# A change to a kernel

A Trainium2 kernel in Tile. Each change is traced through the code before it is run; then its result is given, and at the end why.

## The inputs

From the reference program:

~~~python
D_MODEL = 2048
BATCH = 1
SEQ = 256
DEPTH = 1
N_META = 16
GDN_HEADS = 16
GDN_DK = 128
GDN_DV = 128
CONV_K = 4
CHUNK = 64
FOX_HEADS = 16
FOX_DH = 128
Q_BLOCK = 128
D_FF = 4 * D_MODEL
NORM_EPS = 1e-6
GDN_QK = GDN_HEADS * GDN_DK
GDN_V = GDN_HEADS * GDN_DV
GDN_CONV_DIM = 2 * GDN_QK + GDN_V
FOX_W = FOX_HEADS * FOX_DH
IN_SPLITS = (GDN_CONV_DIM, GDN_V, GDN_HEADS, GDN_HEADS, 3 * FOX_W, FOX_HEADS, D_MODEL, D_MODEL)
N_IN = sum(IN_SPLITS)
IN_SPLIT_IDX = tuple(int(i) for i in np.cumsum(IN_SPLITS)[:-1])
kernel_name = "gdn_fox_gated_hybrid_block"
_drawn_inputs = setup_inputs
def setup_inputs(seed: int = 0) -> dict:
    key = jax.random.key(seed)
    ks = jax.random.split(key, 20)
    f32 = jnp.float32
    nrm = lambda k, shape, scale: jax.random.normal(k, shape, f32) * scale
    gain = lambda k, shape: 1.0 + 0.02 * jax.random.normal(k, shape, f32)
    x = nrm(ks[0], (BATCH, SEQ, D_MODEL), 1.0)
    meta_tokens = nrm(ks[1], (N_META, D_MODEL), 1.0)
    mix_norm_g = gain(ks[2], (DEPTH, D_MODEL))
    w_in = nrm(ks[3], (DEPTH, D_MODEL, N_IN), D_MODEL ** -0.5)
    conv_w = nrm(ks[4], (DEPTH, CONV_K, GDN_CONV_DIM), CONV_K ** -0.5)
    a_log = jnp.log(jax.random.uniform(ks[5], (DEPTH, GDN_HEADS), f32, 1.0, 16.0))
    dt = jnp.exp(jax.random.uniform(ks[6], (DEPTH, GDN_HEADS), f32, math.log(1e-3), math.log(1e-1)))
    dt_bias = dt + jnp.log(-jnp.expm1(-dt))
    gdn_norm_g = gain(ks[7], (DEPTH, GDN_DV))
    w_o_gdn = nrm(ks[8], (DEPTH, GDN_V, D_MODEL), GDN_V ** -0.5)
    fox_q_norm_g = gain(ks[9], (DEPTH, FOX_DH))
    fox_k_norm_g = gain(ks[10], (DEPTH, FOX_DH))
    fox_f_bias = jax.random.uniform(ks[11], (DEPTH, FOX_HEADS), f32, 3.0, 6.0)
    w_o_fox = nrm(ks[12], (DEPTH, FOX_W, D_MODEL), FOX_W ** -0.5)
    w_out = nrm(ks[13], (DEPTH, D_MODEL, D_MODEL), D_MODEL ** -0.5)
    mlp_norm_g = gain(ks[14], (DEPTH, D_MODEL))
    w_up = nrm(ks[15], (DEPTH, D_MODEL, D_FF), D_MODEL ** -0.5)
    w_down = nrm(ks[16], (DEPTH, D_FF, D_MODEL), D_FF ** -0.5)
    final_norm_g = gain(ks[17], (D_MODEL,))
    return {"x": x, "meta_tokens": meta_tokens, "mix_norm_g": mix_norm_g, "w_in": w_in,
            "conv_w": conv_w, "a_log": a_log, "dt_bias": dt_bias, "gdn_norm_g": gdn_norm_g,
            "w_o_gdn": w_o_gdn, "fox_q_norm_g": fox_q_norm_g, "fox_k_norm_g": fox_k_norm_g,
            "fox_f_bias": fox_f_bias, "w_o_fox": w_o_fox, "w_out": w_out, "mlp_norm_g": mlp_norm_g,
            "w_up": w_up, "w_down": w_down, "final_norm_g": final_norm_g}
def setup_inputs(seed=0):
    import zlib
    import numpy as np
    out = dict(_drawn_inputs(seed))
    spreads = {}
    factors = {'mix_norm_g': 4.657,
     'gdn_norm_g': 8.0,
     'fox_q_norm_g': 8.0,
     'fox_k_norm_g': 8.0,
     'mlp_norm_g': 12.695,
     'final_norm_g': 7.906}
    for name, (base, spread) in spreads.items():
        noise = np.random.default_rng([zlib.crc32(name.encode()), seed]).standard_normal(out[name].shape)
        drawn = base * np.exp(spread * noise) if base else spread * noise
        out[name] = __import__('jax').numpy.asarray(drawn.astype(out[name].dtype))
    for name, factor in factors.items():
        out[name] = (out[name] * factor).astype(out[name].dtype)
    return out
~~~

## The kernel

This version passes the check below. Parts that the changes do not touch are left out, as marked.

~~~python
from contextlib import ExitStack
import concourse.bass as bass
import concourse.tile as tile
from concourse import mybir
from concourse.masks import make_identity
from concourse._compat import with_exitstack
F32 = mybir.dt.float32
F32R = mybir.dt.float32r
BF16 = mybir.dt.bfloat16
AF = mybir.ActivationFunctionType
ALU = mybir.AluOpType
AX = mybir.AxisListType
P = 128
D = 2048
KT = D // P
NM = 16
T = NM + 256
H = 16
DFF = 4 * D
EPS = 1e-6
NEG = -1e30
LAST = 8
TMP_BUFS = {"t128": 10, "t272": 10, "t512": 4}
C_Q, C_K, C_V, C_Z = 0, 2048, 4096, 6144
C_B, C_FQ, C_FK, C_FV, C_F = 8192, 8224, 10272, 12320, 14368
C_GA, C_GB = 14384, 16432
@with_exitstack
def hybrid_block(ctx: ExitStack, tc: tile.TileContext, x, meta_tokens, mix_norm_g, w_in, conv_w, a_log,
# ... lines 29 to 39 left out
    const = ctx.enter_context(tc.tile_pool(name="const", bufs=1))
    big = ctx.enter_context(tc.tile_pool(name="big", bufs=6))
    heads = ctx.enter_context(tc.tile_pool(name="heads", bufs=16))
    tmp = ctx.enter_context(tc.tile_pool(name="tmp", bufs=1, reuse_waits="tile"))
    wraw = ctx.enter_context(tc.tile_pool(name="wraw", bufs=3))
    wspl = ctx.enter_context(tc.tile_pool(name="wspl", bufs=3))
    dram = ctx.enter_context(tc.tile_pool(name="dram", bufs=1, space=bass.MemoryType.DRAM))
    psA = ctx.enter_context(tc.tile_pool(name="psA", bufs=4, space=bass.MemoryType.PSUM))
    psS = ctx.enter_context(tc.tile_pool(name="psS", bufs=4, space=bass.MemoryType.PSUM))
    def tt(shape, name, dtype=F32):
        n = 1
        for d in shape[1:]:
            n *= d
        for size, tag in ((128, "t128"), (272, "t272"), (512, "t512")):
            if n <= size:
                return tmp.tile(shape, dtype, name=name, tag=tag, bufs=TMP_BUFS[tag])
        raise ValueError(n)
    def big_tile(shape, name, dtype=F32):
        return big.tile(shape, dtype, name=name, tag="big")
    def head_tile(name, dtype=F32):
        return heads.tile([P, 256], dtype, name=name, tag="head")
    def ps_tile():
        return psS.tile([P, 512], F32, name="ps", tag="ps")
    def acc_tile():
        return psA.tile([P, 512], F32, name="acc", tag="acc")
    act, dve, pe, pool = nc.scalar, nc.vector, nc.tensor, nc.gpsimd
    def acopy(out, in_, scale=1.0):
        act.activation(out=out, in_=in_, func=AF.Copy, scale=scale)
    def f(ap):
        return ap.bitcast(F32)
    tasks = []
    done = set()
    def pump():
        for g in list(tasks):
            try:
                next(g)
            except StopIteration:
                tasks.remove(g)
    def drain():
        while tasks:
            pump()
    def until(*names):
        while not all(n in done for n in names):
            yield
    def pause(n):
        for _ in range(n):
            yield
    def split(raw, nk, ncol):
        wh = wspl.tile([P, nk, ncol], F32R, name="wh", tag="wh")
        wl = wspl.tile([P, nk, ncol], F32R, name="wl", tag="wl")
        with tc.high_priority():
            acopy(wh, raw)
            dve.tensor_tensor(out=wl, in0=raw, in1=f(wh), op=ALU.subtract)
        return wh, wl
    ahead = []
    def load(wv, c0, ncol, k, per):
        raw = wraw.tile([P, per, ncol], F32, name="raw", tag="raw")
        nc.sync.dma_start(out=raw, in_=wv[:, k:k + per, c0:c0 + ncol])
        return raw
    def stream(w, c0, ncol, nkt, k0=0):
        per = 2048 // ncol
        wv = w.rearrange("(kt p) n -> p kt n", p=P)
        for a in range(0, nkt, per):
            raw = ahead.pop(0) if ahead else load(wv, c0, ncol, k0 + a, per)
            half = per // 2
            for b in range(2):
                wh, wl = split(raw[:, b * half:(b + 1) * half, :], half, ncol)
                for i in range(half):
                    yield a + b * half + i, wh[:, i, :], wl[:, i, :]
    def part(m, kt, i, n0, n1):
        return m[kt // 8][:, kt % 8, i, n0:n1]
    def gemm_ws(w, c0, m, n0, n1):
        n = n1 - n0
        accs = [acc_tile(), acc_tile()]
        for kt, wh, wl in stream(w, c0, 256, KT):
            for c in range(2):
                s = slice(c * P, (c + 1) * P)
                o = accs[c][:, 0:n]
                if n <= 256:
                    pe.matmul(accs[c][:, 0:2 * n].rearrange("p (a n) -> p a n", a=2), wh[:, s],
                              m[kt // 8][:, kt % 8, :, n0:n1], start=(kt == 0), stop=False)
                else:
                    pe.matmul(o, wh[:, s], part(m, kt, 0, n0, n1), start=(kt == 0), stop=False)
                    pe.matmul(o, wh[:, s], part(m, kt, 1, n0, n1), start=False, stop=False)
# ... lines 124 to 126 left out
    def sum_parts(dst, acc):
        acopy(dst, acc[:, 256:512])
        dve.tensor_tensor(out=dst, in0=acc[:, 0:256], in1=dst, op=ALU.add)
    def gemm_ts(w, c0, lh, ll, nkt, k0=0, last=0, finish=None):
        accs = [acc_tile(), acc_tile()]
        def step(kt, wh, wl, t):
            a, b = lh(kt, t), ll(kt, t)
            pe.matmul(accs[t], a, wh, start=(kt == 0), stop=False)
            pe.matmul(accs[t], a, wl, start=False, stop=False)
            pe.matmul(accs[t], b, wh, start=False, stop=(kt == nkt - 1))
        for kt, wh, wl in stream(w, c0, 512, nkt, k0):
            for t in range(1 if kt >= nkt - last else 2):
                step(kt, wh, wl, t)
            pump()
        if last:
            finish(0, accs[0])
            for kt, wh, wl in stream(w, c0, 512, last, k0 + nkt - last):
                step(kt + nkt - last, wh, wl, 1)
            finish(1, accs[1])
        return accs
    rs = const.tile([P, 3], F32, name="rs")
    dve.memset(rs, 1.0)
    nh = const.tile([P, 48], F32, name="nh")
    dve.memset(nh, -0.5)
    ph = const.tile([P, 48], F32, name="ph")
    dve.memset(ph, 0.5)
    ones = const.tile([P, P], F32, name="ones")
    dve.memset(ones, 1.0)
    ident = const.tile([P, P], F32, name="ident")
    make_identity(nc, ident)
    pa = tt([16, P], "pa")
    X = big_tile([P, 2, D], "X")
    Xm = big_tile([NM, D], "Xm")
    with tc.high_priority():
# ... lines 161 to 163 left out
        for i in range(4):
            s = slice(i * 512, (i + 1) * 512)
            for t in range(2):
                nc.sync.dma_start(out=X[:, t, s], in_=xf[t * P:(t + 1) * P, s])
            if i % 2 == 0:
                ahead.append(wraw.tile([P, 8, 256], F32, name="raw", tag="raw"))
# ... lines 170 to 176 left out
    ut = const.tile([P, P], F32, name="ut")
    pool.affine_select(out=ut, in_=ones, compare_op=ALU.is_ge, fill=0.0, base=0,
                       pattern=[[1, P]], channel_multiplier=-1)
    identb = const.tile([P, P], BF16, name="identb")
    dve.tensor_copy(out=identb, in_=ident)
    mask_up = const.tile([P, P], F32, name="mask_up")
    dve.tensor_scalar(out=mask_up, in0=ut, scalar1=-1.0, scalar2=-NEG, op0=ALU.add, op1=ALU.mult)
    maskb = const.tile([P, P], BF16, name="maskb")
# ... lines 185 to 187 left out
    def powc(out, in_, e):
        pool.tensor_tensor(out=out, in0=in_, in1=e, op=ALU.pow)
    pT = const.tile([P, 35], F32, name="pT")
    gqk = const.tile([P, 1], F32, name="gqk")
    ps = acc_tile()
    pe.transpose(out=ps[:, 0:16], in_=pa, identity=ident[:16, :16])
    dve.tensor_copy(out=pT[:, 0:16], in_=ps[:, 0:16])
    rp = const.tile([P, 3, 4], F32, name="rp")
    dve.memset(rp, 1.0)
    es = const.tile([P, 3], F32, name="es")
    RU = const.tile([P, T], F32, name="RU")
    def token_row(dst, cols):
        ps = ps_tile()
        n = 0
        for c, r in cols:
            rb = tt([P, P], "rb")
            dve.tensor_scalar(out=rb[:r], in0=ones[:r], scalar1=c, scalar2=None, op0=ALU.mult)
            pe.transpose(out=ps[:, n:n + r], in_=rb[:r], identity=ident[:r, :r])
            n += r
        acopy(dst, ps[:, 0:n])
    def row_scales():
        for i in range(4):
            q = slice(i * 512, (i + 1) * 512)
            act.activation(out=tt([NM, 512], "sq"), in_=Xm[:, q], func=AF.Square, accum_out=rp[:NM, 0, i:i + 1])
            act.activation(out=tt([P, 512], "sq"), in_=X[:, 0, q], func=AF.Square, accum_out=rp[:, 1, i:i + 1])
# ... lines 213 to 216 left out
        dve.tensor_scalar(out=rs, in0=rs, scalar1=1.0 / D, scalar2=EPS, op0=ALU.mult, op1=ALU.add)
        dve.tensor_scalar(out=es, in0=rs, scalar1=EPS, scalar2=None, op0=ALU.mult)
        powc(rs, rs, nh[:, 0:3])
        yield
        token_row(RU, [(rs[:NM, 0:1], NM), (rs[:, 1:2], P), (rs[:, 2:3], P)])
        ps = ps_tile()
# ... lines 223 to 226 left out
    def prepare_u():
        for kt in range(KT):
            s = slice(kt * P, (kt + 1) * P)
            ps = ps_tile()
            pe.transpose(out=ps[:, 0:NM], in_=Xm[:, s], identity=ident[:NM, :NM])
# ... lines 232 to 234 left out
            with tc.high_priority():
                acopy(part(u, kt, 0, 0, T), ps[:, 0:T], scale=g)
                dve.scalar_tensor_tensor(out=part(u, kt, 1, 0, T), in0=ps[:, 0:T], scalar=g,
                                         in1=f(part(u, kt, 0, 0, T)), op0=ALU.mult, op1=ALU.subtract)
# ... lines 239 to 243 left out
    cwT = const.tile([P, 4, 48], F32, name="cwT")
    bc = const.tile([P, 3, H], F32, name="bc")
    sm = const
    def small_columns():
        rawS = wraw.tile([P, KT, 48], F32, name="rawS", tag="raw")
# ... lines 249 to 257 left out
        nc.sync.dma_start(out=bc[:, 2, :], in_=fox_f_bias.partition_broadcast(P))
        yield from pause(6)
        wh, wl = split(rawS, KT, 48)
        acc = acc_tile()
# ... lines 262 to 274 left out
    gt = sm.tile([P, 3, 48], F32, name="gt")
    beta = sm.tile([P, 3, H], F32, name="beta")
    vv = sm.tile([P, 3, 32], F32, name="vv")
    ea = sm.tile([P, H], F32, name="ea")
    e1 = sm.tile([P, 3, 32], F32, name="e1")
    e2 = sm.tile([P, 3, 32], F32, name="e2")
    e3 = sm.tile([P, 3, 32], F32, name="e3")
    gl = sm.tile([P, 3, 32], F32, name="gl")
    G = sm.tile([P, 3, 32], F32, name="G")
    Gl = sm.tile([P, 2, H], F32, name="Gl")
    eGl = sm.tile([P, 2, H], F32, name="eGl")
    kds = sm.tile([P, 2, H], F32, name="kds")
    eG = sm.tile([P, 2, H], F32, name="eG")
    neG = sm.tile([P, 2, H], F32, name="neG")
    DTm = const.tile([NM, H, NM], F32, name="DTm")
    DT = big_tile([P, 2, H, P], "DT")
    def decay(dst, gcol, n):
        np_, nh_ = dst.partition_size(), dst.shape[1]
        if n == NM:
            dve.tensor_tensor(out=dst, in0=dst, op=ALU.subtract,
                              in1=gcol.rearrange("p (h o) -> p h o", o=1).broadcast_to([np_, nh_, n]))
            dve.tensor_tensor(out=dst, in0=dst, op=ALU.add,
                              in1=mask_up[:np_, 0:n].rearrange("p (o i) -> p o i", o=1).broadcast_to([np_, nh_, n]))
        for h in range(nh_ if n > NM else 0):
            dve.scalar_tensor_tensor(out=dst[:, h, :], in0=dst[:, h, :], scalar=gcol[:, h:h + 1],
                                     in1=mask_up[:np_, 0:n], op0=ALU.subtract, op1=ALU.add)
        act.activation(out=dst, in_=dst, func=AF.Exp)
    dG = dram.tile([32, T], F32, name="dG")
    def gates(acc):
# ... lines 304 to 306 left out
        ps = ps_tile()
# ... lines 308 to 311 left out
        dve.memset(gt, 0.0)
        dve.tensor_scalar(out=gt[:NM, 0, :], in0=ps[:NM, 0:48], scalar1=rs[:NM, 0:1], scalar2=None, op0=ALU.mult)
        dve.tensor_tensor(out=gt[:, 1:3, :], in0=ps[:, 48:144].rearrange("p (t c) -> p t c", t=2),
                          in1=rs[:, 1:3].rearrange("p (t o) -> p t o", o=1).broadcast_to([P, 2, 48]), op=ALU.mult)
        act.activation(out=beta, in_=gt[:, :, 0:H], func=AF.Sigmoid)
        dve.tensor_tensor(out=vv[:, :, 0:H], in0=gt[:, :, H:2 * H], in1=bc[:, 1:2, :].broadcast_to([P, 3, H]), op=ALU.add)
        dve.tensor_tensor(out=vv[:, :, H:32], in0=gt[:, :, 32:48], in1=bc[:, 2:3, :].broadcast_to([P, 3, H]), op=ALU.add)
        dve.tensor_scalar(out=vv[:, :, H:32], in0=vv[:, :, H:32], scalar1=-1.0, scalar2=None, op0=ALU.mult)
        dve.scalar_tensor_tensor(out=e1, in0=vv, scalar=-1.0, in1=vv, op0=ALU.mult, op1=ALU.min)
        act.activation(out=e1, in_=e1, func=AF.Exp)
        act.activation(out=ea, in_=bc[:, 0, :], func=AF.Exp)
        yield
        dve.tensor_scalar(out=e2, in0=e1, scalar1=1.0, scalar2=None, op0=ALU.add)
        act.activation(out=e3, in_=e2, func=AF.Ln)
        dve.scalar_tensor_tensor(out=e1, in0=e2, scalar=-1.0, in1=e1, op0=ALU.add, op1=ALU.subtract)
# ... lines 327 to 329 left out
        dve.scalar_tensor_tensor(out=gl, in0=vv, scalar=0.0, in1=e3, op0=ALU.max, op1=ALU.add)
        dve.tensor_scalar(out=gl, in0=gl, scalar1=-1.0, scalar2=None, op0=ALU.mult)
        dve.tensor_tensor(out=gl[:, :, 0:H], in0=gl[:, :, 0:H],
                          in1=ea.rearrange("p (o h) -> p o h", o=1).broadcast_to([P, 3, H]), op=ALU.mult)
# ... lines 334 to 338 left out
        pe.matmul(psc[:, 48:64], ut, gl[:, 1, H:32], start=False, stop=True)
        pe.matmul(psc[:, 64:80], ut, gl[:, 2, 0:H], start=True, stop=True)
        pe.matmul(psc[:, 80:96], ones[:NM, :], gl[:NM, 0, H:32], start=True, stop=False)
        pe.matmul(psc[:, 80:96], ones, gl[:, 1, H:32], start=False, stop=False)
        pe.matmul(psc[:, 80:96], ut, gl[:, 2, H:32], start=False, stop=True)
        pe.matmul(psc[:, 96:112], ones[:NM, :], gl[:NM, 0, 0:H], start=True, stop=True)
        pe.matmul(psc[:, 112:128], ones, gl[:, 1, 0:H], start=True, stop=True)
        dve.memset(G, 0.0)
        dve.tensor_copy(out=G[:NM, 0, :], in_=psc[:NM, 0:32])
        dve.tensor_copy(out=G[:, 1:3, :], in_=psc[:, 32:96].rearrange("p (t c) -> p t c", t=2))
        dve.tensor_copy(out=Gl, in_=psc[:, 96:128].rearrange("p (t c) -> p t c", t=2))
        dve.tensor_scalar(out=G[:, :, H:32], in0=G[:, :, H:32], scalar1=-1.0, scalar2=None, op0=ALU.mult)
        act.activation(out=eGl, in_=Gl, func=AF.Exp)
        dve.memset(kds, 0.0)
        dve.tensor_tensor(out=Gl, in0=Gl, in1=G[:, 0:2, 0:H], op=ALU.subtract)
        act.activation(out=kds[:NM, 0, :], in_=Gl[:NM, 0, :], func=AF.Exp)
        act.activation(out=kds[:, 1, :], in_=Gl[:, 1, :], func=AF.Exp)
        act.activation(out=eG, in_=G[:, 1:3, 0:H], func=AF.Exp)
        dve.tensor_scalar(out=neG, in0=eG, scalar1=-1.0, scalar2=None, op0=ALU.mult)
        yield
        ps = ps_tile()
        pe.matmul(ps[:32, 0:NM], G[:NM, 0, :], ident[:NM, :NM], start=True, stop=True)
        for t in range(2):
            pe.matmul(ps[:32, NM + t * P:NM + (t + 1) * P], G[:, 1 + t, :], ident, start=True, stop=True)
        grow = tt([32, T], "th")
        dve.tensor_copy(out=grow, in_=ps[:32, 0:T])
        pool.dma_start(out=dG, in_=grow)
        pool.dma_start(out=DTm, in_=dG[0:H, 0:NM].partition_broadcast(NM))
        for t in range(2):
            pool.dma_start(out=DT[:, t], in_=dG[0:H, NM + t * P:NM + (t + 1) * P].partition_broadcast(P))
        yield from pause(30)
        decay(DTm, G[:NM, 0, 0:H], NM)
        for t in range(2):
            for hq in range(0, H, 4):
                yield from pause(2)
                decay(DT[:, t, hq:hq + 4], G[:, 1 + t, hq:hq + 4], P)
        done.add("DT")
    tasks.append(small_columns())
    def conv_silu(dst, acc, ct, n, lead):
        w = [cwT[:, k, ct:ct + 1] for k in range(4)]
        ca, cv = tt([P, T], "ca"), tt([P, T], "cv")
        m = n - lead
        with tc.high_priority():
            dve.tensor_tensor(out=ca[:, 0:n], in0=acc[:, 0:n], in1=RU[:, T - n:T], op=ALU.mult)
            acopy(cv[:, 0:m], ca[:, lead:n], scale=w[3])
            for d in range(1, 4):
                off = max(0, d - lead)
                dve.scalar_tensor_tensor(out=cv[:, off:m], in0=ca[:, lead + off - d:n - d], scalar=w[3 - d],
                                         in1=cv[:, off:m], op0=ALU.mult, op1=ALU.add)
        act.activation(out=dst, in_=cv[:, 0:m], func=AF.Silu)
    kT = big_tile([P, H, T], "kT")
    XT = big_tile([P, H, 2, P], "XT")
    XTm = const.tile([P, H, NM], F32, name="XTm")
    pool.memset(XTm, 0.0)
    ssk = sm.tile([P, 3, H], F32, name="ssk")
    dve.memset(ssk, 1.0)
    cst = sm.tile([P, 3, H], F32, name="cst")
    nrk = sm.tile([P, 3, H], F32, name="nrk")
    chunks = ((0, NM), (NM, NM + P), (NM + P, T))
    def trans3(dst, src):
        pe.transpose(out=dst[:NM, 0:P], in_=src[:, 0:NM], identity=ident)
        for t in range(2):
            pe.transpose(out=dst[:, (1 + t) * P:(2 + t) * P], in_=src[:, NM + t * P:NM + (t + 1) * P], identity=ident)
    def sumsq3(ps, dst, h):
        jk = tt([P, P], "jk")
        act.activation(out=jk[:NM], in_=ps[:NM, 0:P], func=AF.Square, accum_out=dst[:NM, 0, h:h + 1])
        for t in range(2):
            act.activation(out=jk, in_=ps[:, (1 + t) * P:(2 + t) * P], func=AF.Square,
                           accum_out=dst[:, 1 + t, h:h + 1])
    XT3 = XT.rearrange("p h t i -> p (h t) i")
    HT = 2 * H
    q = [slice(32 * b, 32 * b + 32) for b in range(4)]
    lo, hi = slice(0, 64), slice(64, 128)
    def identity(Y, n):
        pool.memset(Y, 0.0)
        pool.memset(Y.rearrange("p a b -> p (a b)")[:, ::n + 1], 1.0)
    def substitute(N, Y, W, n, np_):
        for c in range(n - 1, 0, -1):
            w = n - c
            wv_ = W[:, 0:c * w].rearrange("p (a b) -> p a b", a=c)
            i = dve.tensor_tensor(out=wv_, in0=N[:, 0:c, c:c + 1].broadcast_to([np_, c, w]),
                                  in1=Y[:, c:c + 1, c:n].broadcast_to([np_, c, w]), op=ALU.mult)
            if c == n - 1:
                tc.keep_in_program_order(i)
            dve.tensor_tensor(out=Y[:, 0:c, c:n], in0=Y[:, 0:c, c:n], in1=wv_, op=ALU.subtract)
            if c % 2 == 0:
                yield
    def invert():
        I = big_tile([P, 4352], "I")
        N3 = I[:, 0:1024].rearrange("p (r c) -> p r c", c=32)
        Y3 = I[:, 1024:2048].rearrange("p (r c) -> p r c", c=32)
        YT = I[:, 2048:4096].rearrange("p (a c) -> p a c", c=64)
        dA = dram.tile([4, HT, 32, 32], F32, name="dA")
        for b in range(4):
            nc.sync.dma_start(out=dA[b].rearrange("a r c -> r a c"), in_=XT3[q[b], :, q[b]])
        nc.sync.dma_start(out=N3, in_=dA.rearrange("b a r c -> (b a) r c"))
        identity(Y3, 32)
        yield from pause(18)
        yield from substitute(N3, Y3, I[:, 4096:4352], 32, P)
        dve.tensor_copy(out=N3, in_=Y3.rearrange("p a b -> p b a"))
        dY = dram.tile([2, 4, HT, 32, 32], F32, name="dY")
        nc.sync.dma_start(out=dY[0].rearrange("b a r c -> (b a) r c"), in_=Y3)
        nc.sync.dma_start(out=dY[1].rearrange("b a r c -> (b a) r c"), in_=N3)
        pool.memset(YT[0:32, :, 32:64], 0.0)
        for b in range(4):
            nc.sync.dma_start(out=XT3[q[b], :, q[b]], in_=dY[0, b].rearrange("a r c -> r a c"))
            if b < 3:
                cs = slice(32, 64) if b == 1 else slice(0, 32)
                nc.sync.dma_start(out=YT[q[b], :, cs], in_=dY[1, b].rearrange("a r c -> r a c"))
        yield from pause(16)
        B1 = I[:, 0:1024].rearrange("p (a c) -> p a c", c=32)
        for j in range(2):
            js = slice(16 * j, 16 * j + 16)
            ps = ps_tile().rearrange("p (a c) -> p a c", c=32)
            for i in range(16):
                a = 16 * j + i
                pe.matmul(ps[q[1], i, :], XT3[q[0], a, q[1]], YT[q[0], a, 0:32], start=True, stop=True)
                pe.matmul(ps[q[3], i, :], XT3[q[2], a, q[3]], YT[q[2], a, 0:32], start=True, stop=True)
            acopy(B1[q[1], js], ps[q[1]])
            acopy(B1[q[3], js], ps[q[3]])
            yield
        yield
        for j in range(2):
            js = slice(16 * j, 16 * j + 16)
            ps = ps_tile().rearrange("p (a c) -> p a c", c=32)
            for i in range(16):
                a = 16 * j + i
                pe.matmul(ps[q[0], i, :], B1[q[1], a, :], XT3[q[1], a, q[1]], start=True, stop=True)
                pe.matmul(ps[q[2], i, :], B1[q[3], a, :], XT3[q[3], a, q[3]], start=True, stop=True)
                pe.matmul(ps[q[1], i, :], XT3[q[1], a, q[1]], B1[q[1], a, :], start=True, stop=True)
            acopy(XT3[q[0], js, q[1]], ps[q[0]], scale=-1.0)
            acopy(XT3[q[2], js, q[3]], ps[q[2]], scale=-1.0)
            acopy(YT[q[1], js, 0:32], ps[q[1]], scale=-1.0)
            yield
        yield
        B2 = I[:, 0:2048].rearrange("p (a c) -> p a c", c=64)
        for j in range(4):
            js = slice(8 * j, 8 * j + 8)
            ps = ps_tile().rearrange("p (a c) -> p a c", c=64)
            for i in range(8):
                a = 8 * j + i
                pe.matmul(ps[hi, i, :], XT3[lo, a, hi], YT[lo, a, :], start=True, stop=True)
            acopy(B2[hi, js, :], ps[hi])
            yield from pause(2)
        for j in range(4):
            js = slice(8 * j, 8 * j + 8)
            ps = ps_tile().rearrange("p (a c) -> p a c", c=64)
            for i in range(8):
                a = 8 * j + i
                pe.matmul(ps[lo, i, :], B2[hi, a, :], XT3[hi, a, hi], start=True, stop=True)
            acopy(XT3[lo, js, hi], ps[lo], scale=-1.0)
            yield from pause(2)
        done.add("XT")
    def invert_meta():
        dAm = dram.tile([NM, H, NM], F32, name="dAm")
        pool.dma_start(out=dAm, in_=XTm[:NM])
        Nm = tt([H, NM, NM], "Nm")
        pool.dma_start(out=Nm, in_=dAm.rearrange("j h i -> h j i"))
        Ym = tt([H, NM, NM], "Ym")
        identity(Ym, NM)
        yield from pause(18)
        yield from substitute(Nm, Ym, tt([H, 128], "Wm"), NM, H)
        dYm = dram.tile([H, NM, NM], F32, name="dYm")
        pool.dma_start(out=dYm, in_=Ym)
        pool.dma_start(out=XTm[:NM], in_=dYm.rearrange("h j i -> j h i"))
        yield from pause(8)
        done.add("XTm")
    def key_pair(hp, accs):
        for c in range(2):
            h = 2 * hp + c
            conv_silu(kT[:, h, :], accs[c], 16 + h, T, 0)
        yield from pause(4)
        yield from until("DT")
        pss = []
        for c in range(2):
            h = 2 * hp + c
            ps = ps_tile()
            k0 = kT[:, h, 0:NM]
            pe.matmul(ps[:NM, 256:256 + NM], k0, k0, start=True, stop=True)
            for t in range(2):
                kk = kT[:, h, NM + t * P:NM + (t + 1) * P]
                pe.matmul(ps[:, t * P:(t + 1) * P], kk, kk, start=True, stop=True)
            jk = tt([P, P], "jk")
            dve.scalar_tensor_tensor(out=jk[:NM, 0:NM], in0=ps[:NM, 256:256 + NM], scalar=1.0, in1=ident[:NM, :NM],
                                     op0=ALU.mult, op1=ALU.mult, accum_out=ssk[:NM, 0, h:h + 1])
            for t in range(2):
                dve.scalar_tensor_tensor(out=jk, in0=ps[:, t * P:(t + 1) * P], scalar=1.0, in1=ident,
                                         op0=ALU.mult, op1=ALU.mult, accum_out=ssk[:, 1 + t, h:h + 1])
            pss.append(ps)
        hs = slice(2 * hp, 2 * hp + 2)
        dve.tensor_scalar(out=nrk[:, :, hs], in0=ssk[:, :, hs], scalar1=EPS, scalar2=None, op0=ALU.add)
        dve.reciprocal(out=cst[:, :, hs], in_=nrk[:, :, hs])
        dve.tensor_tensor(out=cst[:, :, hs], in0=cst[:, :, hs], in1=beta[:, :, hs], op=ALU.mult)
        for c in range(2):
            h, ps = 2 * hp + c, pss[c]
            dve.scalar_tensor_tensor(out=XTm[:NM, h, :], in0=ps[:NM, 256:256 + NM], scalar=cst[:NM, 0, h:h + 1],
                                     in1=DTm[:, h, :], op0=ALU.mult, op1=ALU.mult)
            for t in range(2):
                dve.scalar_tensor_tensor(out=XT[:, h, t, :], in0=ps[:, t * P:(t + 1) * P],
                                         scalar=cst[:, 1 + t, h:h + 1], in1=DT[:, t, h, :],
                                         op0=ALU.mult, op1=ALU.mult)
        powc(nrk[:, :, hs], nrk[:, :, hs], ph[:, 0:6].rearrange("p (a b) -> p a b", a=3))
        yield
        if hp == H // 2 - 1:
            dve.tensor_tensor(out=kds, in0=kds, in1=cst[:, 0:2, :], op=ALU.mult)
            tasks.append(invert())
            tasks.append(invert_meta())
            done.add("k")
    QF = []
    RQ = sm.tile([P, H, 2], F32, name="RQ")
    def fox_queries(hp, accs):
        for c in range(2):
            QF.append(head_tile("qf"))
            sum_parts(QF[2 * hp + c], accs[c])
        yield from pause(2)
        for h in range(2 * hp, 2 * hp + 2):
            ps = ps_tile()
            for t in range(2):
                pe.transpose(out=ps[:, t * P:(t + 1) * P], in_=QF[h][:, t * P:(t + 1) * P], identity=ident)
            for t in range(2):
                jk = tt([P, P], "jk")
                act.activation(out=jk, in_=ps[:, t * P:(t + 1) * P], func=AF.Square, accum_out=RQ[:, h, t:t + 1])
        yield from pause(2)
        r = RQ[:, 2 * hp:2 * hp + 2, :]
        dve.scalar_tensor_tensor(out=r, in0=es[:, 1:3].rearrange("p (o t) -> p o t", o=1).broadcast_to([P, 2, 2]),
                                 scalar=float(P), in1=r, op0=ALU.mult, op1=ALU.add)
        powc(r, r, nh[:, 0:4].rearrange("p (a b) -> p a b", a=2))
    nk = nf = 0
    for c in "kkkkfkkkfkffffff":
        if c == "k":
            tasks.append(key_pair(nk, gemm_ws(win, C_K + nk * 256, u, 0, T)))
            nk += 1
        else:
            tasks.append(fox_queries(nf, gemm_ws(win, C_FQ + nf * 256, u, NM, T)))
            nf += 1
    QT = big_tile([P, H, 256], "QT")
    ssq = sm.tile([P, 2, H], F32, name="ssq")
    oss = sm.tile([P, 2, H], F32, name="oss")
    def query_pair(hp, accs):
        dst = [QT[:, 2 * hp + c, :] for c in range(2)]
        if "XT" not in done:
            dst = [tt([P, 256], "qt") for c in range(2)]
        for c in range(2):
            conv_silu(dst[c], accs[c], 2 * hp + c, 260, 4)
        yield from pause(4)
        if "XT" not in done:
            yield from until("XT")
            for c in range(2):
                acopy(QT[:, 2 * hp + c, :], dst[c])
        ps = ps_tile()
        for c in range(2):
            for t in range(2):
                pe.transpose(out=ps[:, (2 * c + t) * P:(2 * c + t + 1) * P],
                             in_=QT[:, 2 * hp + c, t * P:(t + 1) * P], identity=ident)
        for c in range(2):
            for t in range(2):
                jk = tt([P, P], "jk")
                act.activation(out=jk, in_=ps[:, (2 * c + t) * P:(2 * c + t + 1) * P], func=AF.Square,
                               accum_out=ssq[:, t, 2 * hp + c:2 * hp + c + 1])
    for hp in range(H // 2):
        accs = gemm_ws(win, C_Q + hp * 256, u, 12, T)
        tasks.append(query_pair(hp, accs))
    o = QT.rearrange("p h (t d) -> p t h d", t=2)
    vms = [const.tile([P, P], F32, name=f"vm{i}") for i in range(2)]
    ptms = [const.tile([P, 256], F32, name=f"ptm{i}") for i in range(2)]
# ... lines 604 to 606 left out
    def value_head(h, acc):
# ... lines 608 to 611 left out
        qq = [QT[:, h, t * P:(t + 1) * P] for t in range(2)]
        yield from pause(4 + 6 * (h % 2))
        yield from until("k", "XT", "XTm")
        ps = ps_tile()
        trans3(ps, vt)
        vm, kdm, ym = vms[h % 2], kdms[h % 2], yms[h % 2]
        V = tt([P, 2, P], "V")
        dve.tensor_scalar(out=vm[:NM], in0=ps[:NM, 0:P], scalar1=nrk[:NM, 0, h:h + 1], scalar2=None, op0=ALU.mult)
        dve.tensor_tensor(out=V, in0=ps[:, P:3 * P].rearrange("p (t d) -> p t d", t=2),
                          in1=nrk[:, 1:3, h:h + 1].broadcast_to([P, 2, P]), op=ALU.mult)
        ps = ps_tile()
        pe.transpose(out=ps[:NM, 0:P], in_=kT[:, h, 0:NM], identity=ident)
        pe.transpose(out=ps[:, P:2 * P], in_=kk[0], identity=ident)
        acopy(kdm[:NM], ps[:NM, 0:P], scale=kds[:NM, 0, h:h + 1])
        kd = tt([P, P], "kd")
        acopy(kd, ps[:, P:2 * P], scale=kds[:, 1, h:h + 1])
        yield from pause(pace)
        ps = ps_tile()
        pe.matmul(ps[:NM, 0:P], XTm[:, h, :], vm, start=True, stop=True)
        acopy(ym[:NM], ps[:NM, 0:P])
        ps = ps_tile()
# ... lines 633 to 635 left out
        for t in range(2):
            dve.scalar_tensor_tensor(out=kq[:, t, :], in0=ps[:, t * P:(t + 1) * P],
                                     scalar=cst[:, 1 + t, h:h + 1], in1=DT[:, t, h, :],
                                     op0=ALU.mult, op1=ALU.mult)
        yield from pause(pace)
        ps = ps_tile()
        pe.matmul(ps[:, 0:P], kdm, ym, start=True, stop=True)
        S = tt([P, P], "S")
        acopy(S, ps[:, 0:P])
        yield from pause(pace)
        for t in range(2):
            ps = ps_tile()
# ... lines 648 to 650 left out
            dve.scalar_tensor_tensor(out=rhs, in0=ps[:, 0:P], scalar=neG[:, t, h:h + 1], in1=V[:, t, :],
                                     op0=ALU.mult, op1=ALU.add)
            acopy(o[:, t, h, :], ps[:, P:2 * P], scale=eG[:, t, h:h + 1])
            yield from pause(pace)
            ps = ps_tile()
            pe.matmul(ps[:, 0:P], XT[:, h, t, :], rhs, start=True, stop=True)
            y = tt([P, P], "y")
            acopy(y, ps[:, 0:P])
            yield from pause(pace)
            ps = ps_tile()
            if t == 0:
                pe.matmul(ps[:, P:2 * P], kd, y, start=True, stop=True)
            pe.matmul(ps[:, 0:P], kq[:, t, :], y, start=True, stop=True)
            if t == 0:
# ... lines 665 to 667 left out
                S = S2
            dve.tensor_tensor(out=o[:, t, h, :], in0=ps[:, 0:P], in1=o[:, t, h, :], op=ALU.add)
            jk = tt([P, P], "jk")
            act.activation(out=jk, in_=o[:, t, h, :], func=AF.Square, accum_out=oss[:, t, h:h + 1])
            yield from pause(pace)
        if h == H - 1:
            done.add("v")
    for hp in range(H // 2):
        accs = gemm_ws(win, C_V + hp * 256, u, 0, T)
        for c in range(2):
            tasks.append(value_head(2 * hp + c, accs[c]))
    while not {"XT", "XTm"} <= done:
        pump()
    kf = big_tile([P, H, T], "kf")
    NC = big_tile([P, H, T], "NC")
    pool.dma_start(out=NC, in_=dG[H:2 * H, :].partition_broadcast(P))
    RK = big_tile([P, H, T], "RK")
    ssf = sm.tile([P, 3, H], F32, name="ssf")
    dve.memset(ssf, 1.0)
    dR = dram.tile([H, T], F32, name="dR")
    def fox_keys(hp, accs):
        src = [acc[:, 0:T] for acc in accs]
        if "v" not in done:
            for c in range(2):
                kt_ = tt([P, T], "kt")
# ... lines 693 to 695 left out
        for c in range(2):
            acopy(kf[:, 2 * hp + c, :], src[c])
        yield from pause(2)
        for c in range(2):
            h = 2 * hp + c
            ps = ps_tile()
            trans3(ps, kf[:, h, :])
            sumsq3(ps, ssf, h)
        yield from pause(2)
        if hp % 2:
            h4 = slice(2 * hp - 2, 2 * hp + 2)
            rk = tt([P, 3, 4], "rk")
            dve.scalar_tensor_tensor(out=rk, in0=ssf[:, :, h4], scalar=1.0 / P,
                                     in1=es.rearrange("p (t o) -> p t o", o=1).broadcast_to([P, 3, 4]),
                                     op0=ALU.mult, op1=ALU.add)
            powc(rk, rk, nh[:, 0:12].rearrange("p (a b) -> p a b", a=3))
            yield from pause(8)
            ps = ps_tile()
            pe.matmul(ps[:4, 0:NM], rk[:NM, 0, :], ident[:NM, :NM], start=True, stop=True)
# ... lines 715 to 719 left out
            pool.dma_start(out=RK[:, h4, :], in_=dR[h4].partition_broadcast(P))
            yield from pause(8)
            for h in range(2 * hp - 2, 2 * hp + 2):
                dve.scalar_tensor_tensor(out=kf[:, h, :], in0=kf[:, h, :], scalar=gqk, in1=RK[:, h, :],
# ... lines 724 to 730 left out
    ybl = []
    rng = (slice(0, 144), slice(144, 416))
    vnms = vms[0:2]
    def fox_head(h, acc):
# ... lines 735 to 737 left out
        ps = ps_tile()
# ... lines 739 to 745 left out
        for t in range(2):
# ... lines 747 to 749 left out
            act.activation(out=tl[:, rng[t]], in_=tl[:, rng[t]], func=AF.Exp, bias=nm[:, t:t + 1],
                           accum_out=su[:, t:t + 1])
        yield from pause(2)
        ps = ps_tile()
        trans3(ps, vt)
        vn = tt([P, 2, P], "vn")
        vnm, ptm = vnms[h % 2], ptms[h % 2]
        for t in range(2):
            acopy(vn[:, t, :], ps[:, (1 + t) * P:(2 + t) * P], scale=rs[:, 1 + t:2 + t])
        acopy(vnm[:NM], ps[:NM, 0:P], scale=rs[:NM, 0:1])
        yield
        dve.reciprocal(out=su, in_=su)
        for t in range(2):
            dve.tensor_scalar(out=tl[:, rng[t]], in0=tl[:, rng[t]], scalar1=su[:, t:t + 1], scalar2=None,
                              op0=ALU.mult)
        yield from pause(4)
        ps, ps2 = ps_tile(), ps_tile()
        pe.transpose(out=ps[:, 0:128], in_=tl[:, 16:144], identity=ident)
# ... lines 768 to 773 left out
        dve.tensor_copy(out=ptm[:NM], in_=ps2[:NM, 0:256])
        yield from pause(2)
        ps = ps_tile()
        pe.matmul(ps[:, 0:256], vn[:, 0, :], pt[:, 0:256], start=True, stop=False)
# ... lines 778 to 787 left out
    fac = sm.tile([P, 2, H], F32, name="fac")
# ... lines 789 to 791 left out
    def u_t(i):
        return lambda kt, t: part(u, kt, i, NM + t * P, NM + (t + 1) * P)
    def cols(m):
        return lambda kt, t: m[:, kt, t * P:(t + 1) * P]
# ... lines 796 to 798 left out
    for n in range(4):
        accs = gemm_ts(win, C_Z + n * 512, u_t(0), u_t(1), KT)
        yy = []
        for t in range(2):
            zs = tt([P, 512], "sg")
            r = rs[:, 1 + t:2 + t]
            act.activation(out=zs, in_=accs[t], func=AF.Sigmoid, scale=r)
            dve.scalar_tensor_tensor(out=zs, in0=accs[t], scalar=r, in1=zs, op0=ALU.mult, op1=ALU.mult)
            for i in range(4):
# ... lines 808 to 812 left out
        for i in range(2):
            ps = ps_tile()
            for j in range(2):
                for t in range(2):
                    pe.transpose(out=ps[:, (2 * j + t) * P:(2 * j + t + 1) * P],
                                 in_=yy[t][:, (2 * i + j) * P:(2 * i + j + 1) * P], identity=ident)
            hs = slice(4 * n + 2 * i, 4 * n + 2 * i + 2)
            psv = ps.rearrange("p (h t) -> p h t", h=2)
            acopy(yah[:, hs, :], psv, scale=gdn_g)
            dve.scalar_tensor_tensor(out=yal[:, hs, :], in0=psv, scalar=gdn_g, in1=f(yah[:, hs, :]),
                                     op0=ALU.mult, op1=ALU.subtract)
    mT = big_tile([P, KT, 256], "mT")
    def to_T(dst, src, n, scale=None):
        for i in range(2):
            ps = ps_tile()
# ... lines 828 to 831 left out
            psv = ps.rearrange("p (h t) -> p h t", h=2)
            hs = slice(4 * n + 2 * i, 4 * n + 2 * i + 2)
            if scale is None:
                acopy(dst[:, hs, :], psv)
            else:
                for j in range(2):
                    k = 4 * n + 2 * i + j
                    hi_, lo_ = part(dst, k, 0, 0, 256), part(dst, k, 1, 0, 256)
                    acopy(hi_, psv[:, j, :], scale=scale(k))
                    dve.scalar_tensor_tensor(out=lo_, in0=psv[:, j, :], scalar=scale(k), in1=f(hi_),
                                             op0=ALU.mult, op1=ALU.subtract)
    for n in range(4):
        accs = gemm_ts(win, C_GA + n * 512, u_t(0), u_t(1), KT)
        sga = []
        for t in range(2):
            sg = tt([P, 512], "sga")
            act.activation(out=sg, in_=accs[t], func=AF.Sigmoid, scale=rs[:, 1 + t:2 + t])
            sga.append(sg)
        accs = gemm_ts(wog, n * 512, cols(yah), cols(yal), KT)
# ... lines 851 to 854 left out
        for t in range(2):
            sg = tt([P, 512], "sg")
            act.activation(out=sg, in_=accs[t], func=AF.Sigmoid, scale=rs[:, 1 + t:2 + t])
            sgb.append(sg)
        accs = gemm_ts(wof, n * 512, cols(ybh), lambda kt, t: ybl[kt][:, t * P:(t + 1) * P], KT)
# ... lines 860 to 872 left out
    mss = sm.tile([P, 2, 4], F32, name="mss")
    for n in range(4):
        accs = gemm_ts(wot, n * 512, cols(mh), cols(ml), KT)
        ns = slice(n * 512, (n + 1) * 512)
        for t in range(2):
            dve.tensor_tensor(out=hm[:, t, ns], in0=accs[t], in1=hm[:, t, ns], op=ALU.add)
# ... lines 879 to 881 left out
    def rstd(ss, name, n):
        r = sm.tile([P, n], F32, name=name)
        dve.tensor_reduce(out=r, in_=ss, axis=AX.X, op=ALU.add)
        dve.tensor_scalar(out=r, in0=r, scalar1=1.0 / D, scalar2=EPS, op0=ALU.mult, op1=ALU.add)
        powc(r, r, nh[:, 0:n])
        return r
    r2 = rstd(mss, "r2", 2)
    RB = RU[:, 0:256]
    token_row(RB, [(r2[:, t:t + 1], P) for t in range(2)])
    fss = sm.tile([P, 2, 4], F32, name="fss")
    for a in range(2):
# ... lines 893 to 910 left out
        def high(kt, t):
            return h1h[kt // 16][:, kt % 16, t * P:(t + 1) * P]
        def low(kt, t):
            return h1l[kt][:, t * P:(t + 1) * P]
        if a == 0:
            for n in range(4):
                accs = gemm_ts(wdn, n * 512, high, low, 32)
                ns = slice(n * 512, (n + 1) * 512)
                for t in range(2):
                    dve.tensor_tensor(out=hm[:, t, ns], in0=accs[t], in1=hm[:, t, ns], op=ALU.add)
            continue
        def residual(t, n, acc):
            ns = slice(n * 512, (n + 1) * 512)
            dve.tensor_tensor(out=hm[:, t, ns], in0=acc, in1=hm[:, t, ns], op=ALU.add)
            jk = tt([P, 512], "sg")
            act.activation(out=jk, in_=hm[:, t, ns], func=AF.Square, accum_out=fss[:, t, n:n + 1])
            dve.tensor_tensor(out=hm[:, t, ns], in0=hm[:, t, ns], in1=gF[:, ns], op=ALU.mult)
        def finish(t, acc):
            with tc.high_priority():
                finish_rows(t, acc)
        def finish_rows(t, acc):
            residual(t, 3, acc)
            r = rstd(fss[:, t:t + 1, :], f"rf{t}", 1)
            for n in range(4):
                ns = slice(n * 512, (n + 1) * 512)
                if n == 1:
                    acopy(hm[:, t, ns], hm[:, t, ns], scale=r)
                else:
                    dve.tensor_scalar(out=hm[:, t, ns], in0=hm[:, t, ns], scalar1=r, scalar2=None, op0=ALU.mult)
                nc.sync.dma_start(out=outf[t * P:(t + 1) * P, ns], in_=hm[:, t, ns])
        for n in range(4):
            accs = gemm_ts(wdn, n * 512, high, low, 32, k0=32, last=LAST if n == 3 else 0, finish=finish)
            if n < 3:
                for t in range(2):
                    residual(t, n, accs[t])
_INS = ['x', 'meta_tokens', 'mix_norm_g', 'w_in', 'conv_w', 'a_log', 'dt_bias', 'gdn_norm_g', 'w_o_gdn',
        'fox_q_norm_g', 'fox_k_norm_g', 'fox_f_bias', 'w_o_fox', 'w_out', 'mlp_norm_g', 'w_up', 'w_down',
        'final_norm_g']
def kernel(**inputs):
# ... lines 950 to 956 left out
    for name in _INS:
        a = _np.ascontiguousarray(inputs[name])
        arrays[f"in_{name}_dram"] = a
        args.append(nc.dram_tensor(f"in_{name}_dram", a.shape, _mybir.dt.from_np(a.dtype), kind="ExternalInput").ap())
    args.append(nc.dram_tensor("out_0_dram", (1, 256, 2048), _mybir.dt.float32, kind="ExternalOutput").ap())
# ... lines 962 to 966 left out
~~~

## The check

Each version is built for the chip and then run in the instruction-level simulator with its race detector on. The run must end, and the outputs must be finite and agree with the reference within bounds. A version can fail by a data race, a semaphore race, a deadlock, NaN or inf, wrong values, a read of memory that it has not written, or a refusal by the build. The simulator fills memory that was never written with NaN and refuses most reads of bytes that still belong to an earlier tile. Tile gives a tile its slot at its first write; tiles of one tag take their slots in the order in which the code first writes them, while other ready work may be reordered; a deadlock over slots is found when the kernel is built.

## Change 1, to the kernel above

~~~diff
--- before.py
+++ after.py
@@ -446,48 +446,44 @@
                 cs = slice(32, 64) if b == 1 else slice(0, 32)
                 nc.sync.dma_start(out=YT[q[b], :, cs], in_=dY[1, b].rearrange("a r c -> r a c"))
         yield from pause(16)
-        B1 = I[:, 0:1024].rearrange("p (a c) -> p a c", c=32)
-        for j in range(2):
-            js = slice(16 * j, 16 * j + 16)
-            ps = ps_tile().rearrange("p (a c) -> p a c", c=32)
-            for i in range(16):
-                a = 16 * j + i
-                pe.matmul(ps[q[1], i, :], XT3[q[0], a, q[1]], YT[q[0], a, 0:32], start=True, stop=True)
-                pe.matmul(ps[q[3], i, :], XT3[q[2], a, q[3]], YT[q[2], a, 0:32], start=True, stop=True)
-            acopy(B1[q[1], js], ps[q[1]])
-            acopy(B1[q[3], js], ps[q[3]])
-            yield
-        yield
-        for j in range(2):
-            js = slice(16 * j, 16 * j + 16)
-            ps = ps_tile().rearrange("p (a c) -> p a c", c=32)
-            for i in range(16):
-                a = 16 * j + i
-                pe.matmul(ps[q[0], i, :], B1[q[1], a, :], XT3[q[1], a, q[1]], start=True, stop=True)
-                pe.matmul(ps[q[2], i, :], B1[q[3], a, :], XT3[q[3], a, q[3]], start=True, stop=True)
-                pe.matmul(ps[q[1], i, :], XT3[q[1], a, q[1]], B1[q[1], a, :], start=True, stop=True)
-            acopy(XT3[q[0], js, q[1]], ps[q[0]], scale=-1.0)
-            acopy(XT3[q[2], js, q[3]], ps[q[2]], scale=-1.0)
-            acopy(YT[q[1], js, 0:32], ps[q[1]], scale=-1.0)
-            yield
-        yield
-        B2 = I[:, 0:2048].rearrange("p (a c) -> p a c", c=64)
-        for j in range(4):
-            js = slice(8 * j, 8 * j + 8)
-            ps = ps_tile().rearrange("p (a c) -> p a c", c=64)
+        B1 = [I[:, i * 256:(i + 1) * 256].rearrange("p (a c) -> p a c", c=32) for i in range(2)]
+        B2 = [I[:, 1024 + i * 512:1536 + i * 512].rearrange("p (a c) -> p a c", c=64) for i in range(2)]
+        G4 = HT // 8
+        for step in range(G4 + 3):
+            g = [step - i if 0 <= step - i < G4 else None for i in range(4)]
+            ps12, ps34 = ps_tile(), ps_tile()
+            p1 = ps12[:, 0:256].rearrange("p (a c) -> p a c", c=32)
+            p2 = ps12[:, 256:512].rearrange("p (a c) -> p a c", c=32)
+            p3 = ps34.rearrange("p (a c) -> p a c", c=64)
+            def mm(o_, a_, b_):
+                pe.matmul(o_, a_, b_, start=True, stop=True)
             for i in range(8):
-                a = 8 * j + i
-                pe.matmul(ps[hi, i, :], XT3[lo, a, hi], YT[lo, a, :], start=True, stop=True)
-            acopy(B2[hi, js, :], ps[hi])
-            yield from pause(2)
-        for j in range(4):
-            js = slice(8 * j, 8 * j + 8)
-            ps = ps_tile().rearrange("p (a c) -> p a c", c=64)
-            for i in range(8):
-                a = 8 * j + i
-                pe.matmul(ps[lo, i, :], B2[hi, a, :], XT3[hi, a, hi], start=True, stop=True)
-            acopy(XT3[lo, js, hi], ps[lo], scale=-1.0)
-            yield from pause(2)
+                a0, a1, a2, a3 = [8 * x + i if x is not None else None for x in g]
+                if a2 is not None:
+                    mm(p3[hi, i, :], XT3[lo, a2, hi], YT[lo, a2, :])
+                if a3 is not None:
+                    mm(p3[lo, i, :], B2[g[3] % 2][hi, i, :], XT3[hi, a3, hi])
+                if a0 is not None:
+                    mm(p1[q[1], i, :], XT3[q[0], a0, q[1]], YT[q[0], a0, 0:32])
+                    mm(p1[q[3], i, :], XT3[q[2], a0, q[3]], YT[q[2], a0, 0:32])
+                if a1 is not None:
+                    b1 = B1[g[1] % 2]
+                    mm(p2[q[0], i, :], b1[q[1], i, :], XT3[q[1], a1, q[1]])
+                    mm(p2[q[2], i, :], b1[q[3], i, :], XT3[q[3], a1, q[3]])
+                    mm(p2[q[1], i, :], XT3[q[1], a1, q[1]], b1[q[1], i, :])
+            js = [slice(8 * x, 8 * x + 8) if x is not None else None for x in g]
+            if g[0] is not None:
+                for b in (1, 3):
+                    acopy(B1[g[0] % 2][q[b]], p1[q[b]])
+            if g[1] is not None:
+                acopy(XT3[q[0], js[1], q[1]], p2[q[0]], scale=-1.0)
+                acopy(YT[q[1], js[1], 0:32], p2[q[1]], scale=-1.0)
+                acopy(XT3[q[2], js[1], q[3]], p2[q[2]], scale=-1.0)
+            if g[2] is not None:
+                acopy(B2[g[2] % 2][hi], p3[hi])
+            if g[3] is not None:
+                acopy(XT3[lo, js[3], hi], p3[lo], scale=-1.0)
+            yield from pause(4)
         done.add("XT")
     def invert_meta():
         dAm = dram.tile([NM, H, NM], F32, name="dAm")
~~~

### Trace

1. The diff is one hunk inside `invert()`, replacing four sequential loops by one pipelined loop.
- `B1` becomes two views of `I`, floats 0:256 and 256:512, shape [P, 8, 32]. `B2` becomes two views, floats 1024:1536 and 1536:2048, shape [P, 8, 64].
- `G4 = HT // 8` = 4, `step` runs 0..6, and stage i works on group `step - i`.
- Each step takes two tiles of tag "ps" (pool `psS`, 4 slots): `ps12`, split into `p1` (columns 0:256) and `p2` (256:512), and `ps34`, viewed as `p3` [P, 8, 64].
- The matmuls of all four stages are interleaved per `i`, all `start=True, stop=True`.
- The `acopy` evacuations follow the matmul loop, and `pause(4)` ends the step. No explicit semaphores are touched.

2. Schedule by hand, g = [g0, g1, g2, g3]:
- step 0: [0,-,-,-]
- step 1: [1,0,-,-]
- step 2: [2,1,0,-]
- step 3: [3,2,1,0]
- step 4: [-,3,2,1]
- step 5: [-,-,3,2]
- step 6: [-,-,-,3]

Every group 0..3 passes every stage once. `a = 8*x + i` covers 0..31, which equals HT. Coverage matches the old loops.

3. Do the new `B1` and `B2` views overwrite live data in `I`? `B1` lies in `N3` (0:1024) and `B2` in `Y3` (1024:2048). Their last readers are `dma_start(out=dY[0]..., in_=Y3)` and `dma_start(out=dY[1]..., in_=N3)`, traced before the loop, so Tile tracks the write-after-read. Data flow orders them too: `B1` depends on `YT`, which is loaded from `dY[1]`, and `B2` depends on `XT3[q[0], a, q[0]]`, which is loaded from `dY[0]`. `YT` is 2048:4096 and is disjoint from both views.

4. Double buffers. In step 1, `mm(p2[q[0]...], b1[q[1], i, :], ...)` reads `B1[0]`, written in step 0 by `acopy(B1[g[0] % 2][q[b]], p1[q[b]])` on quadrants 1 and 3, exactly those read. Step 1 writes `B1[1]`. Step 2 reads `B1[1]` and writes `B1[0]` after its step-1 readers. `B2[0][hi]` is written in step 2 and read in step 3, `B2[1]` is written in step 3 and read in step 4, and step 6 reads `B2[1]` from step 5. Each read finds its own group's data.

5. Operands of `XT3` and `YT`, group 0:
- Stage 0 (step 0) reads `XT3[q[0], a, q[1]]` and `XT3[q[2], a, q[3]]` in their original state. Stage 1 overwrites them in step 1.
- Stage 2 (step 2) reads `YT[lo, a2, :]`. Block q0 × 0:32 comes from the DMA, q0 × 32:64 from `pool.memset(YT[0:32, :, 32:64], 0.0)`, q1 × 32:64 from the DMA with `b == 1`, and q1 × 0:32 from step 1's `acopy(YT[q[1], js[1], 0:32], ...)`.
- Stage 3 (step 3) reads `XT3[hi, a3, hi]`, whose q2 × q3 block was updated in step 1. Its q3 × q2 block is read exactly as before the change.
- Stage 3 overwrites `XT3[lo, js[3], hi]`, last read by stage 2 in step 2.

The arithmetic order per group is unchanged.

6. PSUM reads. `p1[q[1]]` and `p1[q[3]]` are written for all 8 `i` when g0 is set, `p2[q[0..2]]` when g1 is set, `p3[hi]` when g2 is set, `p3[lo]` when g3 is set. Each `acopy` carries the same guard, so nothing unwritten is read. Shapes agree: [32,8,32] and [64,8,64].

7. Written-bits. Every matmul has `start=True`. The Trainium skill, "PSUM — Partial Sum Buffer", states that such a matmul clears bits and not data, so `p2` writes leave `p1` values intact. Nothing accumulates here.

8. Slots. `ps34` is never written in steps 0 and 1, and `ps12` is never written in steps 5 and 6. A slot is given at first write, so these take none. Written tiles need only earlier slots to free, and each is evacuated inside its own step before the `yield`. In steps 2 to 4 `ps34` is first written before `ps12`, which needs two of four slots. No cycle over slots arises from these lines. The handling of a never-written tile by the builder is not decided by the printed code.

9. TensorE neighbours in one bank. The row tile follows the start partition of the SBUF operands and the column tile follows the output's start partition. The PSUM page named in step 7 reports that two TensorE writes from different row tiles of one tiling mode into one bank × quadrant raise the collision error or give wrong sums, and that software must synchronize them. Tile gives two TensorE instructions queue order only. The old loops, per bank:
- Stage 0: row 0 → q1, row 64 → q3.
- Stage 1: row 32 → q0, row 96 → q2, row 32 → q1.
- Stages 2 and 3: separate banks.

No quadrant was written from two row tiles, which resolves why mixed row tiles in one bank passed.

10. New `ps34`: `mm(p3[hi, i, :], XT3[lo, a2, hi], YT[lo, a2, :])` is row 0 → quadrants 2 and 3. `mm(p3[lo, i, :], B2[..][hi, i, :], XT3[hi, a3, hi])` is row 64 → quadrants 0 and 1. The quadrants are disjoint, so this bank keeps the old property.

11. New `ps12`, step 1, i = 0, in issue order:
- `mm(p1[q[1], i, :], XT3[q[0], a0, q[1]], YT[q[0], a0, 0:32])`: row 0, quadrant 1, columns 0:32.
- `p1[q[3]]`: row 64, quadrant 3.
- `p2[q[0]]`: row 32, quadrant 0.
- `p2[q[2]]`: row 96, quadrant 2.
- `mm(p2[q[1], i, :], XT3[q[1], a1, q[1]], b1[q[1], i, :])`: row 32, quadrant 1, columns 256:288.

`p1` and `p2` are halves of one [P, 512] fp32 tile, one 2 KiB bank. Quadrant 1 is written from row tile 0 and from row tile 32, both 32×32 tiles with 32 output columns.

12. Does anything order that pair? The outputs share no bytes and the inputs were all produced in earlier steps, so no data dependency exists. At i = 1 in step 1, the row-0 write to `p1[q[1], 1, :]` directly follows the row-32 write to `p2[q[1], 0, :]` in the code, because a2 and a3 are `None`. The Trainium skill, "TensorE: Matmul & The Clock Gate", shows matmuls on different row groups starting a few ns apart and overlapping, so in-order start and end does not keep their writes apart. Disjoint columns do not help, since collision goes by bank × quadrant. The pair recurs for all 8 `i` in steps 1, 2 and 3, and no printed line puts a wait between them.

13. Weighing. Data flow, indices, written regions and slots close. The fault left is the unsynchronized pair of row tiles 0 and 32 writing quadrant 1 of the `ps12` bank, first met in step 1 and present on every schedule. A refusal at build over that pair or over the unwritten tiles ranks lower. The forecast is a PSUM bank conflict, a data race.

Verdict before the run: it fails with a data race (chance of passing: 24 in 100).

### Result

The version failed with a data race.

~~~text
PsumBankConflict: PSUM bank conflict (core 0): PE WRITE(ps_2502) and the earlier PE WRITE(ps_2502) both use PSUM bank 5, partitions 32-63, and nothing orders them: the earlier instruction is PE instruction #1681 and engine PE is only synchronized with PE instructions through #1671. PSUM collision: two Tensor Engine matmuls from different row tiles (stationary operands at SBUF partitions 32 and 0, tiling mode 32x32) write the same PSUM bank quadrant (partitions 32-63 and 32-63) without ordering. The PE array runs different row tiles of one tiling mode concurrently; on trn2 this is NRT error 1004 (PSUM_COLLISION) at 4 or more fp32 columns per matmul and silently wrong sums at 1-2 columns.
Prior Instruction I-2508 :  PE Matmult out=[dt.float32@ps_2502_set+16640:[[512, 32], [1, 32]]] in=[dt.float32@I_2008_set+139264:[[4352, 32], [1, 32]], dt.float32@XT_172_set+131104:[[4096, 32], [1, 32]]] start_tensor_calc=True stop_tensor_calc=True tile_size=(32, 32) tile_position=(32, 32) 
Current Instruction I-2509 :  PE Matmult out=[dt.float32@ps_2502_set+16416:[[512, 32], [1, 32]]] in=[dt.float32@I_2008_set+2624:[[4352, 32], [1, 32]], dt.float32@XT_172_set+1184:[[4096, 32], [1, 32]]] start_tensor_calc=True stop_tensor_calc=True tile_size=(32, 32) tile_position=(0, 32) 
~~~

## Trying a fix

Step 11 of the trace, with step 12 on ordering, found this fault. I-2508 is `mm(p2[q[1], i, :], ...)` at tile_position (32, 32), and I-2509 is the next `mm(p1[q[1], i, :], ...)` at (0, 32). Both write bank 5, partitions 32-63, of `ps12`.

~~~diff
--- before.py
+++ after.py
@@ -452,7 +452,7 @@
         for step in range(G4 + 3):
             g = [step - i if 0 <= step - i < G4 else None for i in range(4)]
-            ps12, ps34 = ps_tile(), ps_tile()
-            p1 = ps12[:, 0:256].rearrange("p (a c) -> p a c", c=32)
-            p2 = ps12[:, 256:512].rearrange("p (a c) -> p a c", c=32)
+            ps1, ps2, ps34 = ps_tile(), ps_tile(), ps_tile()
+            p1 = ps1[:, 0:256].rearrange("p (a c) -> p a c", c=32)
+            p2 = ps2[:, 0:256].rearrange("p (a c) -> p a c", c=32)
             p3 = ps34.rearrange("p (a c) -> p a c", c=64)
             def mm(o_, a_, b_):
~~~

Two live tiles never share a bank, so quadrant 1 is written from row tile 0 in `ps1` and from row tile 32 in `ps2`. Inside each remaining bank every quadrant has one row tile. Steps 2 and 3 now need three of the four "ps" slots instead of two; the printed tasks evacuate their own tiles before yielding, so a slot deadlock looks unlikely. The failing version already built with unwritten tiles. A fault in a later step may still show. Chance of passing: 87 in 100.

The patched version passed the check.

The pass confirms that moving `p1` and `p2` to separate banks removes the reported pair and that three "ps" tiles per step still get their slots; the patched version was not run on a chip. It cures the fault with separate banks, not with a wait between the two matmuls; a third tile may still have to wait for its slot. It gives up the shared bank, while the four stages stay interleaved. Moving only `p2[q[1]]` to a tile of its own would also separate the row tiles.

## Why change 1 failed

The rule is in the Trainium skill, "PSUM — Partial Sum Buffer": unordered TensorE writes from different row tiles of one tiling mode into one bank × quadrant collide. Before the change each stage took its own `ps_tile()`, so no quadrant saw two row tiles.

With 32 fp32 columns per matmul a chip would be harmed too, by error 1004 per that page (not run). The page also quotes a wider vendor rule: different row tiles may not access one bank at once. `p1`, `p2` and `p3` still mix row tiles across quadrants, and the simulator pass does not settle that for the chip.

The trace in hindsight. Steps 11 and 12 decided it; step 12 named the exact pair reported, at `i` = 1 of `step` 1.

Step 3 is false in "`B2` depends on `XT3[q[0], a, q[0]]`". The matmul feeding `B2` reads `XT3[lo, a2, hi]` and `YT[lo, a2, :]`; the link to `dY[0]` runs through `XT3[q[1], a1, q[1]]` into `YT[q[1], js[1], 0:32]`. The conclusion holds.

Step 8 left never-written tiles to the builder: the failing version built and ran, and the patched version, which passed, has such tiles too. Step 13's doubt about a build refusal is settled the same way. Step 10's shared `p3` bank survives in the patched version, in the simulator only. The try's view of slots covered only the printed tasks; parts of tasks that share the tag "ps" are left out, so that point rests on the passed build and run.

To carry over. When a change puts the outputs of matmuls that each use only part of the array's rows into one PSUM tile, list for each quadrant of that bank the start partition of every writer's SBUF operands. Two different row tiles of one tiling mode on one quadrant with no wait or explicit drain between them collide, even on disjoint columns.
